# A change to a kernel

A Trainium2 kernel in Tile. Each change is traced through the code before it is run; then its result is given, and at the end why.

## The inputs

From the reference program:

~~~python
D_MODEL = 1024
BATCH = 1
SEQ = 256
DEPTH = 2
N_MEM = 256
HEAD_DIM = 64
MIX_WIDTH = D_MODEL
MEM_HEADS = 4
MEM_WIDTH = MEM_HEADS * HEAD_DIM
MAIN_WIDTH = MIX_WIDTH - MEM_WIDTH
SB_HEADS = MAIN_WIDTH // HEAD_DIM
CONV_WIDTH = 3
D_FF = -(-8 * D_MODEL // (3 * 256)) * 256
N_A_LAYERS = DEPTH // 2
N_B_LAYERS = DEPTH - N_A_LAYERS
BLOCK_Q = 128
EPS = 1e-6
CHUNK = 64
N_META = 16
Q_BLOCK = 128
N_MIXERS = 3
NEG_INF = -1e30
REL_BUCKETS = 32
REL_MAX_DIST = 128
REL_HEADS = 16
D_FF_2 = 2816
A_HEADS = 8
A_HD = 64
A_VD = 2 * A_HD
B_HEADS = 16
B_Q_RANK = 256
B_KV_RANK = 256
B_VD = 64
IDX_HEADS = 8
IDX_DIM = 64
TOPK_MAX = 256
C_Q_HEADS = 16
C_KV_HEADS = 2
C_GROUP = C_Q_HEADS // C_KV_HEADS
C_HD = 64
WINDOW = 128
WINDOW_CHUNKS = -(-WINDOW // CHUNK)
C_BEHIND = WINDOW_CHUNKS * CHUNK
_drawn_inputs = setup_inputs
def setup_inputs(seed=0):
    out = dict(first_inputs(seed))
    for name, value in second_inputs(seed + 1).items():
        if name != "x":
            out[name + "_2"] = value
    return out
def setup_inputs(seed=0):
    import zlib
    import numpy as np
    out = dict(_drawn_inputs(seed))
    spreads = {}
    factors = {'kv_norm': 2.742, 'mem_norm': 5.979, 'b_q_norm_2': 8.0}
    for name, (base, spread) in spreads.items():
        noise = np.random.default_rng([zlib.crc32(name.encode()), seed]).standard_normal(out[name].shape)
        drawn = base * np.exp(spread * noise) if base else spread * noise
        out[name] = __import__('jax').numpy.asarray(drawn.astype(out[name].dtype))
    for name, factor in factors.items():
        out[name] = (out[name] * factor).astype(out[name].dtype)
    return out
~~~

## The kernel

This version passes the check below. Parts that the changes do not touch are left out, as marked.

~~~python
from contextlib import ExitStack
import concourse.bass as bass
import concourse.tile as tile
from concourse import mybir
F32 = mybir.dt.float32
F32R = mybir.dt.float32r
AF = mybir.ActivationFunctionType
ALU = mybir.AluOpType
AX = mybir.AxisListType
PSUM = bass.MemoryType.PSUM
P = 128
S = 256
NM = 16
T = S + NM
D = 1024
KD = 8
# ... lines 17 to 19 left out
PAIRS = 6
EPS = 1e-6
LAM_INIT = 0.8 - 0.6 * 1.0
NBKT = 32
RELW = 2 * T - 1
ROW = RELW + 1
BIG = 1e30
HUGE = 3e38
TOPK = 64
PIECE = 1024
# ... lines 30 to 43 left out
def stream_plan():
    plan = []
    def put(name, n, cols, first=0, piece=PIECE):
        plan.extend((name, i, cols, piece) for i in range(first, first + n))
    def ffn(i):
        put(f"gu{i}", KF, 2048)
        put(f"wd{i}", 11, 2048)
    def wo(i):
        n = len(WO_FIRST[i])
        put(f"wo{i}", 4, 2 * n * P, piece=n * P)
        put(f"wo{i}b", 1, (KD - n) * D, piece=(KD - n) * P)
    put("a_in", 3, 2048)
    put("mkv0", 2, 2048)
    put("a_in", 7, 2048, 3)
    put("mkv1", 2, 2048)
    wo(0)
    ffn(0)
    for name, i in MIX1:
        put(name, 1, 2048, i)
    wo(1)
    ffn(1)
    ffn(2)
    put("aw", 12, 2048)
# ... lines 67 to 79 stand in the diff
class Net:
    def __init__(self, ctx, tc, a, out):
        self.ctx, self.tc, self.nc, self.a, self.out = ctx, tc, tc.nc, a, out
        self.uid = 0
        self.plan = stream_plan()
        self.pieces = [(i, x) for i, (_, _, c, n) in enumerate(self.plan) for x in range(0, c, n)]
        self.nraw, self.look = 3, 4
        self.pos = 0
        self.raws, self.parts = {}, {}
        self.dma_at = self.split_at = 0
    def pool(self, name, bufs=1, space=None, ctx=None, **kw):
        if space is not None:
            kw["space"] = space
        return (ctx or self.ctx).enter_context(self.tc.tile_pool(name=name, bufs=bufs, **kw))
    def nm(self, s):
        self.uid += 1
        return f"{s}_{self.uid}"
    def t(self, pool, shape, tag, dt=F32, bufs=None):
        return pool.tile(shape, dt, tag=tag, name=self.nm(tag), bufs=bufs)
    def banks(self, **tags):
        assert sum(tags.values()) <= 8
        self.psctx.close()
        self.ps = self.pool(self.nm("ps"), 1, PSUM, ctx=self.psctx, reuse_waits="tile")
        self.ps_tags = tags
    def bank(self, tag="mm"):
        return self.ps.tile([P, 512], F32, tag=tag, name=self.nm(tag), bufs=self.ps_tags[tag])
    def _dma(self, upto):
        while self.dma_at < min(upto, len(self.plan)):
            i = self.dma_at
            name, j, c, _ = self.plan[i]
# ... lines 110 to 129 left out
    def take(self, name, k):
        i = self.pos
        chunk = self.pieces[i][0]
        assert self.plan[chunk][0] == name, (self.plan[chunk], name)
        self._split(i + 1)
        self._dma(chunk + self.nraw)
        h, l, c = self.parts.pop(i)
        self.pos += 1
        return tuple(x[:, :c].rearrange("p (k m) -> p k m", k=k) for x in (h, l))
    def ahead(self):
        self._split(self.pos + self.look)
    def mm3(self, out, w, x, first, last, chk=False):
        mm = self.nc.tensor.matmul
        wh, wl = w
        xh, xl = x
        mm(out, wh, xh, start=first, stop=False, skip_group_check=chk)
        mm(out, wh, xl, start=False, stop=False, skip_group_check=chk)
        mm(out, wl, xh, start=False, stop=last, skip_group_check=chk)
    def split_act(self, h, l, src):
        self.nc.scalar.copy(h, src)
        self.nc.vector.tensor_tensor(l, src, h.bitcast(F32), ALU.subtract)
    def split_scaled(self, h, l, src, col):
        self.nc.scalar.activation(h, src, AF.Copy, scale=col)
        self.nc.vector.scalar_tensor_tensor(l, src, col, h.bitcast(F32), ALU.mult, ALU.subtract)
    def g(self, name, i=0, rows=P):
        o = GOFF[name] + i
        return self.gains[:rows, o : o + 1]
    def exp_ln(self):
        self.tc.keep_in_program_order(self.nc.scalar.preload_act_table_set("natural_log_exp_and_others"))
    def rsq(self, out, src, n, tmp=None, pool=False):
# ... lines 160 to 167 stand in the diff
        nc.scalar.activation(t, t, AF.Exp, scale=-0.5)
        if pool:
            tt = nc.gpsimd.tensor_tensor
            tt(u, u, t, ALU.mult)
            tt(u, u, t, ALU.mult)
            tt(u, u, t, ALU.mult)
            nc.vector.scalar_tensor_tensor(out, t, 1.5, u, ALU.mult, ALU.add)
        else:
            stt = nc.vector.scalar_tensor_tensor
            stt(u, src, n * EPS, t, ALU.add, ALU.mult)
            stt(u, u, -0.5 / n, t, ALU.mult, ALU.mult)
            stt(out, u, 1.5, t, ALU.add, ALU.mult)
    def sumsq(self, src, cols, eng=None):
        nc = self.nc
        n = len(src)
        acc = None
        for k in range(n):
            sq = self.t(self.p_ev, [P, T], "sq")
            nc.scalar.activation(sq[:, :cols], src[k], AF.Square)
            if acc is None:
                acc = sq
# ... lines 189 to 198 left out
    def y_tile(self, pool=None, cols=T):
        return tuple(self.t(pool or self.p_x, [P, KD, cols], "x" + c, F32R) for c in "hl")
# ... lines 201 to 205 left out
    def dense(self, name, x, cols, c0=0, first_phase=False, order=None, m_n=2, ps=("mm", "mm")):
        order = order or list(range(KD))
        xs = [(x[0][:, k, c0 : c0 + cols], x[1][:, k, c0 : c0 + cols]) for k in range(KD)]
        ws, banks = [], []
        cut = KD - 1 if first_phase else KD
        for m in range(m_n):
            ws.append(self.take(name, KD))
            banks.append(self.bank(ps[m]))
            self.over_k(banks[m][:, :cols], ws[m], xs, order, 0, cut)
        for m in range(m_n):
            self.over_k(banks[m][:, :cols], ws[m], xs, order, cut, KD)
        return banks
# ... lines 218 to 221 left out
    def token_major(self, name, x, rc, dst):
        ws = [self.take(name, 4) for _ in range(2)]
        for tt in range(2):
# ... lines 225 to 229 left out
            vh, vl = dst(tt)
            self.split_scaled(vh, vl, b[:, :S], rc[:, tt : tt + 1])
    def ffn(self, i, xp, r, cols, res, res_scale):
        nc = self.nc
        with ExitStack() as ctx:
# ... lines 235 to 247 left out
            for j in range(KF):
                banks = self.dense(f"gu{i}", xp, cols, first_phase=j == 0, ps=("mm", "z"))
# ... lines 250 to 271 left out
    def out_proj(self, i, y, cols, res):
        name, first = f"wo{i}", WO_FIRST[i]
        for order in (first, [k for k in range(KD) if k not in first]):
            n = len(order)
            for m in range(KD):
                w = self.take(name, n)
                bank = self.bank()
# ... lines 279 to 283 left out
    def run(self, upto=99):
# ... lines 285 to 288 left out
        self.banks(mm=3, z=3, o=2)
# ... lines 290 to 293 left out
        self.p_sm = self.pool("sm", 4)
# ... lines 295 to 303 left out
        self.ident = const.tile([P, P], F32, name="ident")
        self.ones = const.tile([P, P], F32, name="ones")
# ... lines 306 to 313 left out
        self.one = const.tile([P, 1], F32, name="one")
# ... lines 315 to 354 left out
    def row_scale(self, src, cols):
        ss = self.sumsq(src, cols)
# ... lines 357 to 359 left out
    def block_ffn(self, i, res, cols, gain, scale):
        xp = self.norm_in(res, cols, gain)
        r = self.row_scale(res, cols)
        self.ffn(i, xp, r, cols, res, scale)
    def mem_side(self, i, mx, r_row, r_col, pk, tag):
# ... lines 365 to 367 left out
        banks = self.dense(f"mkv{i}", mx, S)
# ... lines 369 to 373 left out
        vh = self.t(pk, [P, 2, S], tag + "vh", F32R)
        vl = self.t(pk, [P, 2, S], tag + "vl", F32R)
# ... lines 376 to 378 left out
    def pad_pairs(self, vh, vl, src, col, rows=P):
        s4 = src.rearrange("p (a e d) -> p a e d", e=2, d=64)
        for e in range(2):
            o = slice(192 * e, 192 * e + 64)
            if col is None:
                self.split_act(vh[:, :, o], vl[:, :, o], s4[:, :, e])
            else:
                self.split_scaled(vh[:, :, o], vl[:, :, o], s4[:, :, e], col)
    def cols_of(self, r_row, dst):
        b = self.bank("o")
        for tt in range(2):
            self.nc.tensor.transpose(b[:, tt * P : (tt + 1) * P], r_row[:, tt * P : (tt + 1) * P], self.ident)
        self.nc.vector.tensor_copy(dst, b[:, : 2 * P].rearrange("p (a b) -> p a b", a=2)[:, :, 0])
    def mem_pair(self, qm, mk, mv, p, y, pt, nb=2):
# ... lines 393 to 429 left out
    def pair_out(self, y, k, o):
        for e in range(2):
            r = slice(64 * e, 64 * e + 64)
            self.split_act(y[0][r, k, :S], y[1][r, k, :S], o[r, e * S : (e + 1) * S])
# ... lines 434 to 444 left out
    def block1_mix0(self, Xr):
# ... lines 446 to 448 left out
        with ExitStack() as ctx:
            pt = self.pool("mix0", 2, ctx=ctx)
            p1 = self.pool("mix0s", 1, ctx=ctx)
            xp = self.y_tile()
            ss = self.bank("o")
            for k in range(KD):
                self.split_scaled(xp[0][:, k, :S], xp[1][:, k, :S], Xr[k], self.g("mix0", k))
                sq = self.t(pt, [P, S], "sq0", bufs=4)
# ... lines 457 to 460 left out
            qh = self.t(p1, [P, 2, S], "qmh", F32R)
            ql = self.t(p1, [P, 2, S], "qml", F32R)
            banks = self.dense("a_in", xp, S)
# ... lines 464 to 485 left out
            for c in range(1, 10):
# ... lines 487 to 494 left out
                if c == 2:
# ... lines 496 to 500 left out
                    ss = self.sumsq(mems, S)
# ... lines 502 to 511 left out
    def block1_mix1(self, Xr):
        nc = self.nc
        with ExitStack() as ctx:
            pt = self.pool("mix1", 2, ctx=ctx)
            p1 = self.pool("mix1s", 1, ctx=ctx)
# ... lines 517 to 524 left out
            vh = self.t(p1, [P, 2, PAIRS, P], "vh", F32R)
            vl = self.t(p1, [P, 2, PAIRS, P], "vl", F32R)
# ... lines 527 to 531 left out
            def pair(p, q):
                avs = []
                for e in range(2):
                    rows = slice(e * 64, e * 64 + 64)
# ... lines 536 to 548 left out
                    mm = nc.tensor.matmul
# ... lines 550 to 575 left out
            def values(c):
                self.token_major("vsh", xk, rc, lambda tt: tuple(
                    v[:, tt, 2 * c : 2 * c + 2].rearrange("p a b -> p (a b)") for v in (vh, vl)))
                self.ahead()
# ... lines 580 to 606 left out
    def rel_table(self, pool):
# ... lines 608 to 612 left out
        nrb = self.t(pool, [NBKT, 16], "nrb", bufs=1)
        nc.vector.tensor_scalar(nrb, rb, -1.0, None, ALU.mult)
        t = self.rel_t
        for lo, hi in ((0, 512), (512, RELW)):
            b = self.bank("o")
            nc.tensor.matmul(b[:16, : hi - lo], nrb, oh[:, lo:hi], start=True, stop=True)
            nc.vector.tensor_copy(t[:, lo:hi], b[:16, : hi - lo])
        self.scr = self.tc.dram_tile([16, P, ROW], F32, name="scr")
        self.todo = list(range(16))
    def background(self):
        if self.todo:
            h = self.todo.pop(0)
            src = self.rel_t[h : h + 1, None, :].to_broadcast([1, P, RELW])
            self.nc.sync.dma_start(self.scr[h : h + 1, :, :RELW], src)
    def bias_tile(self, pool, h, meta):
        nc = self.nc
        b = self.t(pool, [P, 432], "nb")
        base = self.scr[h : h + 1, 0, 0:1]
        off = base.offset
        jobs = [(P, 127, T, 0), (P, 255, 144, T)] + ([(NM, T - 1, NM, 416)] if meta else [])
        for rows, c, n, at in jobs:
# ... lines 634 to 639 stand in the diff
        Xf = [X[:, k, :] for k in range(KD)]
        ss1 = self.sumsq(Xr, S)
        r1 = self.t(self.p_sm1(), [P, T], "r1")
        nc.vector.memset(r1[:, :NM], 1.0)
        self.rsq(r1[:, NM:], ss1[:, :S], D)
        for k in range(KD):
            nc.scalar.activation(Xr[k], Xr[k], AF.Copy, scale=self.g("fin", k))
        xp = self.norm_in(Xf, T, "l1_0")
        ss2 = self.sumsq(Xf, T)
        R = self.t(self.p_sm1(), [P, T], "R")
        nc.vector.tensor_tensor(R, ss2[:, :T], r1, ALU.mult)
        nc.vector.tensor_tensor(R, R, r1, ALU.mult)
        self.rsq(R, R, D)
        nc.vector.tensor_tensor(R, R, r1, ALU.mult)
        for k in range(KD):
            nc.gpsimd.tensor_tensor(Xr[k], Xr[k], r1[:, NM:], ALU.mult)
        self.ffn(2, xp, R, T, Xf, 0.5)
# ... lines 657 to 660 left out
    def diff_mix(self, X, Xf):
        nc, a = self.nc, self.a
        NH, LAG = 8, 2
        self.banks(mm=2, s=2, t=1, n=1, o=2)
        with ExitStack() as ctx:
            pt = self.pool("dif", 2, ctx=ctx)
            p1 = self.pool("difs", 1, ctx=ctx)
            pb = self.pool("difb", 2 * LAG + 2, ctx=ctx)
            xp = self.norm_in(Xf, T, "lm_0")
            R = self.row_scale(Xf, T)
# ... lines 671 to 690 left out
            def head_norm(x, gcol, tag):
                sq = self.t(pt, [P, T], tag + "sq", bufs=1)
                nc.scalar.activation(sq, x, AF.Square)
                ss = self.bank("n")
# ... lines 695 to 702 left out
            def prep(h):
                xs = []
                for bank in self.dense("aw", xp, T, first_phase=h == 0):
                    x = self.t(pt, [P, T], f"hx{len(xs)}")
                    nc.vector.tensor_tensor(x, bank[:, :T], R, ALU.mult)
                    xs.append(x)
                self.ahead()
                (v,) = self.dense("aw", xp, T, m_n=1)
                vx = self.t(pt, [P, T], "vx", bufs=1)
                nc.scalar.copy(vx, v[:, :T])
                self.ahead()
                nbs = []
                for m in range(2):
                    nb = self.bias_tile(pb, m * NH + h, True)
                    nc.gpsimd.memset(nb[:64, T - 64 : T], BIG)
                    nc.gpsimd.memset(nb[:64, 416 - 64 : 416], BIG)
                    nbs.append(nb)
                qs = head_norm(xs[0], gq, "q")
                ks = head_norm(xs[1], self.g("ak"), "k")
                b = self.bank("n")
                vs = tuple(self.t(pt, [P, 3, P], "v" + c, F32R, bufs=LAG + 1) for c in "hl")
                b3 = b[:, :384].rearrange("p (a b) -> p a b", a=3)
                for i, n in ((0, P), (1, P), (2, NM)):
                    nc.tensor.transpose(b3[:n, i], vx[:, i * P : i * P + n], self.ident)
                for i, n in ((0, P), (1, P), (2, NM)):
                    self.split_scaled(vs[0][:n, i], vs[1][:n, i], b3[:n, i], Rc[:n, i : i + 1])
                return qs, ks, vs, nbs
            def attend(h, qs, ks, vs, nbs):
                pm = []
                for m in range(2):
                    rows = slice(m * 64, m * 64 + 64)
# ... lines 734 to 737 left out
                    L = self.t(pt, [P, 432], f"L{m}")
                    st = self.t(self.p_sm, [P, 6], f"st{m}")
# ... lines 740 to 743 left out
                    for i, (qc, n, at, r) in enumerate(SEGS):
                        nc.scalar.activation(L[:r, at : at + n], L[:r, at : at + n], AF.Exp, scale=-1.0,
                                             bias=st[:r, i : i + 1], accum_out=st[:r, 3 + i : 4 + i])
                    nc.vector.reciprocal(st[:, 3:5], st[:, 3:5])
                    nc.vector.reciprocal(st[:NM, 5:6], st[:NM, 5:6])
                    if m:
                        nc.vector.tensor_scalar(st[:, 3:5], st[:, 3:5], nlam, None, ALU.mult)
                        nc.vector.tensor_scalar(st[:NM, 5:6], st[:NM, 5:6], nlam[:NM], None, ALU.mult)
                    else:
                        for i, (qc, n, at, r) in enumerate(SEGS):
                            c = slice(at, at + n)
                            nc.gpsimd.tensor_tensor(L[:r, c], L[:r, c], st[:r, 3 + i : 4 + i].to_broadcast([r, n]), ALU.mult)
                    pm.append((L, st))
                (L0, s0), (L1, s1) = pm
                for i, (qc, n, at, r) in enumerate(SEGS):
                    c = slice(at, at + n)
                    nc.vector.scalar_tensor_tensor(L0[:r, c], L1[:r, c], s1[:r, 3 + i : 4 + i], L0[:r, c], ALU.mult, ALU.add)
                b1, b2 = self.bank("t"), self.bank("o")
                pT = self.probs_t(L0, pt, b1, b2[:, T:], True)
                o = b2
                self.apply_v(o, NM, pT, lambda i, n: (vs[0][:n, i], vs[1][:n, i]), True, True, meta=True)
                sq = self.t(pt, [P, T], "osq", bufs=1)
                nc.scalar.activation(sq, o[:, :T], AF.Square)
                ss = b1
                nc.tensor.matmul(ss[:, :T], self.ones, sq, start=True, stop=True)
                self.rsq(sq, ss[:, :T], P, tmp=(pt, "o"))
                nc.vector.scalar_tensor_tensor(sq, o[:, :T], gs, sq, ALU.mult, ALU.mult)
# ... lines 771 to 779 stand in the diff
        nc = self.nc
        tr = nc.tensor.transpose
        tr(b1[:, :P], L[:, T : T + P], self.ident)
        tr(b1[:, P : 2 * P], L[:, :P], self.ident)
        tr(b1[:, 2 * P : 3 * P], L[:, P : 2 * P], self.ident)
        tr(b1[:NM, 3 * P : 4 * P], L[:, 2 * P : T], self.ident)
        tr(b2[:NM, :P], L[:, T + P : T + P + NM], self.ident)
        w2 = P
        if meta:
            tr(b2[:NM, P : P + NM], L[:NM, 416:432], self.ident[:NM, :NM])
            w2 += NM
        h1 = self.t(pt, [P, 4 * P], "pTh", F32R)
        l1 = self.t(pt, [P, 4 * P], "pTl", F32R)
        h2 = self.t(pt, [NM, P + NM], "pRh", F32R)
        l2 = self.t(pt, [NM, P + NM], "pRl", F32R)
        self.split_act(h1[:, : 3 * P], l1[:, : 3 * P], b1[:, : 3 * P])
        self.split_act(h1[:NM, 3 * P :], l1[:NM, 3 * P :], b1[:NM, 3 * P :])
        self.split_act(h2[:, :w2], l2[:, :w2], b2[:NM, :w2])
        return (h1, l1), (h2, l2)
    def apply_v(self, o, c0, pT, v, first, last, meta=False):
        (h1, l1), (h2, l2) = pT
        a, b = slice(c0, c0 + P), slice(c0 + P, c0 + 2 * P)
        m = self.mm3
        m(o[:, c0 : c0 + S], v(0, P), (h1[:, :S], l1[:, :S]), first, False, chk=True)
        m(o[:, b], v(1, P), (h1[:, S : S + P], l1[:, S : S + P]), False, False, chk=True)
        m(o[:, b], v(2, NM), (h1[:NM, S + P :], l1[:NM, S + P :]), False, False, chk=True)
        m(o[:, a], v(1, NM), (h2[:, :P], l2[:, :P]), False, last and not meta, chk=True)
        if meta:
# ... lines 808 to 864 stand in the diff
                self.mm3(bw[:8, :S], (w[0][:, k], w[1][:, k]), (xp[0][:, k, NM:], xp[1][:, k, NM:]), k == 0, k == KD - 1)
# ... lines 866 to 876 stand in the diff
                b = self.bank()
                for k in range(2):
                    c = slice(m * P, (m + 1) * P)
# ... lines 880 to 896 stand in the diff
                    else:
# ... lines 898 to 995 stand in the diff
    half, exact = NBKT // 2, NBKT // 4
    rel = np.arange(-(T - 1), T)
    n = np.abs(rel)
    ratio = np.log(np.maximum(n, 1).astype(np.float32) / np.float32(exact)).astype(np.float32)
    large = exact + (ratio / np.float32(math.log(128 / exact)) * np.float32(half - exact)).astype(np.int32)
    large = np.minimum(large, half - 1)
    return np.where(rel > 0, half, 0) + np.where(n < exact, n, large)
def layout(inputs):
    import numpy as np
    x = {k: np.asarray(v) for k, v in inputs.items()}
    f32 = np.float32
    out = {}
    def fm(a):
        t, d = a.shape
        return np.ascontiguousarray(a.T.reshape(d // P, P, t).transpose(1, 0, 2))
# ... lines 1011 to 1013 left out
    def pieces(name, ps, per):
        out[name] = np.stack([np.concatenate(ps[i : i + per], axis=1) for i in range(0, len(ps), per)])
    def chunks(name, w, order=None, width=P, per=2):
        n = w.shape[1] // width
        order = range(n) if order is None else order
        pieces(name, [chunk(w[:, j * width : (j + 1) * width], width) for j in order], per)
    def wo(i, w):
        first = WO_FIRST[i]
        for name, ks, per in ((f"wo{i}", first, 2), (f"wo{i}b", [k for k in range(KD) if k not in first], KD)):
            rows = np.concatenate([w[k * P : (k + 1) * P] for k in ks])
# ... lines 1024 to 1036 left out
    chunks("a_in", a_in, order)
# ... lines 1038 to 1043 left out
        ffn(2 + 2 * i, x["ffn1_wi_2"][i][:, :FF], x["ffn1_wi_2"][i][:, FF:], x["ffn1_wo_2"][i])
        ffn(3 + 2 * i, x["ffn2_wi_2"][i][:, :FF], x["ffn2_wi_2"][i][:, FF:], x["ffn2_wo_2"][i])
        wo(2 + i, x["w_out_2"][i])
    kv = x["w_kv_shared"]
    chunks("ksh", kv[:, :768])
    chunks("vsh", kv[:, 768:], width=2 * P, per=1)
    chunks("b_in", x["b_in"][0])
    order = []
    for h in range(8):
        order += [h, 8 + h, 16 + h]
# ... lines 1054 to 1066 stand in the diff
    qk = x["a_qk_norm_2"][0]
    cols = {
        "mem": col(x["mem_norm"]), "mix0": col(x["mix_norm"][0]), "mix1": col(x["mix_norm"][1]),
        "kv": col(x["kv_norm"]), "ffn0": col(x["ffn_norm"][0]), "ffn1": col(x["ffn_norm"][1]),
        "fin": col(x["final_norm"]),
        "l1_0": col(x["ln_ffn1_2"][0]), "l1_1": col(x["ln_ffn1_2"][1]),
        "lm_0": col(x["ln_mix_2"][0]), "lm_1": col(x["ln_mix_2"][1]),
        "l2_0": col(x["ln_ffn2_2"][0]), "l2_1": col(x["ln_ffn2_2"][1]),
        "conv": np.concatenate([col(x["conv_w"][0][j]) for j in range(3)], axis=1),
        "aq": np.concatenate([qk[0], qk[0]])[:, None], "ak": np.concatenate([qk[1], qk[1]])[:, None],
        "sub": col(x["a_subln_2"][0]),
        "cq": col(x["b_latent_norm_2"][0][0]), "ckv": col(x["b_latent_norm_2"][0][1]),
        "bq": col(x["b_q_norm_2"][0]),
    }
    out["gains"] = np.concatenate([cols[n] for n, _ in GAINS], axis=1)
# ... lines 1082 to 1084 left out
    out["cident"] = np.eye(P, dtype=f32)
    blk = np.zeros((P, P), f32)
    blk[:64, :64] = blk[64:, 64:] = 1
    out["cblk"] = blk
    out["ctri"] = np.where(np.arange(P)[:, None] >= np.arange(P)[None, :], -1, 0).astype(f32)
    oh = np.zeros((NBKT, RELW), f32)
    oh[_rel_buckets(), np.arange(RELW)] = 1
    out["coh"] = oh
    return {k: np.ascontiguousarray(v) for k, v in out.items()}
def build(nc, tc, aps, out, upto=99):
    with ExitStack() as ctx:
        Net(ctx, tc, aps, out).run(upto)
def kernel(**inputs):
    import numpy as _np
    import concourse.bacc as _bacc
    import concourse.tile as _tile
    from concourse import mybir as _mybir
    from concourse.bass_utils import run_bass_kernel_spmd as _run
    lay = layout(inputs)
    nc = _bacc.Bacc("TRN2", target_bir_lowering=False, num_devices=1)
    arrays, aps = {}, {}
    for name, arr in lay.items():
# ... lines 1107 to 1113 stand in the diff
    return _np.ascontiguousarray(got.transpose(2, 1, 0).reshape(1, S, D))
~~~

## The check

Each version is built for the chip and then run in the instruction-level simulator with its race detector on. The run must end, and the outputs must be finite and agree with the reference within bounds. A version can fail by a data race, a semaphore race, a deadlock, NaN or inf, wrong values, a read of memory that it has not written, or a refusal by the build. The simulator fills memory that was never written with NaN and refuses most reads of bytes that still belong to an earlier tile. Tile gives a tile its slot at its first write; tiles of one tag take their slots in the order in which the code first writes them, while other ready work may be reordered; a deadlock over slots is found when the kernel is built.

## Change 1, to the kernel above

~~~diff
--- before.py
+++ after.py
@@ -67,13 +67,17 @@
     wo(2)
     ffn(3)
     ffn(4)
-    put("bw", 2, 2048)
-    put("bw2", 1, 1024)
+    put("bw", 1, 2048)
+    put("bwi", 1, 1024)
     put("bwx", 1, 64)
     put("uqi", 1, 1024)
-    for i in range(4):
+    put("bw2", 1, 2048)
+    put("uq", 1, 1024)
+    put("uv", 1, 512)
+    put("uq", 1, 1024, 1)
+    for i in range(1, 4):
         put("uv", 1, 512, i)
-        put("uq", 1, 2048, i)
+        put("uq", 2, 1024, 2 * i)
     wo(3)
     ffn(5)
     return plan
@@ -160,8 +164,9 @@
         nc = self.nc
         rows, cols = out.shape
         p, tag = tmp or (self.p_ev, "")
-        t = self.t(p, [P, T], tag + "nr", bufs=1)[:rows, :cols]
-        u = self.t(p, [P, T], tag + "nr2", bufs=1)[:rows, :cols]
+        w = cols if tmp else T
+        t = self.t(p, [P, w], tag + "nr", bufs=1)[:rows, :cols]
+        u = self.t(p, [P, w], tag + "nr2", bufs=1)[:rows, :cols]
         nc.scalar.activation(t, src, AF.Ln, scale=1.0 / n, bias=self.eps[:rows])
         if pool:
             nc.scalar.activation(u, src, AF.Identity, scale=-0.5 / n, bias=self.neps[:rows])
@@ -634,6 +639,13 @@
             src = bass.AP(base.tensor, off + c, [[ROW - 1, rows], [1, n]])
             nc.sync.dma_start(b[:rows, at : at + n], src)
         return b
+    def dsa_bias(self, pool, h, W, bufs):
+        b = self.t(pool, [P, W], "nb", bufs=bufs)
+        base = self.scr[h : h + 1, 0, 0:1]
+        for at, c, n in ((0, T - 1, P), (P, T - 1 - NM, NM), (W - T, T - 1 - NM - P, T)):
+            src = bass.AP(base.tensor, base.offset + c, [[ROW - 1, P], [1, n]])
+            self.nc.sync.dma_start(b[:, at : at + n], src)
+        return b
     def boundary_ffn(self, X):
         nc = self.nc
         Xr = [X[:, k, NM:] for k in range(KD)]
@@ -771,9 +783,9 @@
                 self.split_act(y[0][:, h], y[1][:, h], sq)
             st = [prep(h) for h in range(LAG)]
             for h in range(NH):
-                attend(h, *st[h])
                 if h + LAG < NH:
                     st.append(prep(h + LAG))
+                attend(h, *st[h])
             self.out_proj(2, y, T, Xf)
         self.banks(mm=3, z=3, o=2)
     def probs_t(self, L, pt, b1, b2, meta):
@@ -808,57 +820,53 @@
             m(o[:, :NM], v(0, NM), (h2[:, P:], l2[:, P:]), False, last, chk=True)
     def dsa_mix(self, X, Xr, Xf):
         nc, a = self.nc, self.a
+        NH, LAG = 16, 3
+        self.banks(mm=2, s=2, b=1, n=1, o=2)
         with ExitStack() as ctx:
             p1 = self.pool("dsas", 1, ctx=ctx)
             stage = ctx.enter_context(ExitStack())
-            pa = self.pool("dsaa", 1, ctx=stage)
+            pa = self.pool("dsaa", 1, ctx=stage, reuse_waits="tile")
             xp = self.norm_in(Xf, T, "lm_1")
             R = self.row_scale(Xf, T)
             gk = p1.tile([P, 2], F32, name="gk")
             nc.vector.tensor_tensor(gk, self.gains[:, GOFF["ckv"] : GOFF["ckv"] + 2],
                                     self.gains[:, GOFF["bq"] : GOFF["bq"] + 2], ALU.mult)
-            nc.vector.tensor_scalar(gk, gk, -0.0625, None, ALU.mult)
-            def latent(banks, c0, cols):
+            nc.vector.tensor_scalar(gk, gk, -16.0, None, ALU.mult)
+            def latent(banks, c0, cols, pool):
                 xs = []
                 for b in banks:
-                    x = self.t(pa, [P, T], self.nm("lat"))[:, :cols]
+                    x = self.t(pool, [P, T], self.nm("lat"))[:, :cols]
                     nc.vector.tensor_tensor(x, b[:, :cols], R[:, c0:], ALU.mult)
                     xs.append(x)
                 ss = self.sumsq(xs, cols)
-                r = self.t(pa, [P, T], self.nm("latr"))[:, :cols]
+                r = self.t(pool, [P, T], self.nm("latr"))[:, :cols]
                 self.rsq(r, ss[:, :cols], 256)
                 return xs, r
-            def two(name):
-                return (self.t(p1, [P, 2, T], name + "h", F32R), self.t(p1, [P, 2, T], name + "l", F32R))
-            def scaled(dst, k, x, g, r, cols):
+            def two(name, cols):
+                return tuple(self.t(p1, [P, 2, cols], name + c, F32R) for c in "hl")
+            def scaled(dst, k, c0, x, g, r, cols):
                 t = self.t(self.p_ev, [P, T], "ea")[:, :cols]
                 nc.vector.scalar_tensor_tensor(t, x, g, r, ALU.mult, ALU.mult)
-                self.split_act(dst[0][:, k, :cols], dst[1][:, k, :cols], t)
-            cq, ckv, ckg = two("cq"), two("ckv"), two("ckg")
+                self.split_act(dst[0][:, k, c0 : c0 + cols], dst[1][:, k, c0 : c0 + cols], t)
+            cq, ckv, ckg = two("cq", S), two("ckv", 32 + T), two("ckg", P + T)
             bq = self.dense("bw", xp, S, c0=NM, first_phase=True)
             self.ahead()
-            xs, r = latent(bq, NM, S)
+            xs, r = latent(bq, NM, S, pa)
             for k in range(2):
-                scaled(cq, k, xs[k], self.g("cq", k), r, S)
-            bi = self.dense("bw", xp, T)
+                scaled(cq, k, 0, xs[k], self.g("cq", k), r, S)
+            (bi,) = self.dense("bwi", xp, T, m_n=1)
             self.ahead()
             ki = self.t(pa, [P, T], "ki")
-            nc.vector.tensor_tensor(ki, bi[0][:, :T], R, ALU.mult)
+            nc.vector.tensor_tensor(ki, bi[:, :T], R, ALU.mult)
             kq = self.t(pa, [P, T], "kq")
             nc.scalar.activation(kq, ki, AF.Square)
-            ssk = self.bank("o")
+            ssk = self.bank("n")
             nc.tensor.matmul(ssk[:, :T], self.blk, kq, start=True, stop=True)
             self.rsq(kq, ssk[:, :T], 64)
             kih = self.t(pa, [P, T], "kih", F32R)
             kil = self.t(pa, [P, T], "kil", F32R)
             nc.vector.scalar_tensor_tensor(ki, ki, 0.125, kq, ALU.mult, ALU.mult)
             self.split_act(kih, kil, ki)
-            bk = self.dense("bw2", xp, T, m_n=1)
-            self.ahead()
-            xs, r = latent([bi[1], bk[0]], 0, T)
-            for k in range(2):
-                scaled(ckv, k, xs[k], self.g("ckv", k), r, T)
-                scaled(ckg, k, xs[k], gk[:, k : k + 1], r, T)
             w = self.take("bwx", KD)
             bw = self.bank()
             for k in range(KD):
@@ -866,11 +874,6 @@
             self.ahead()
             wi = p1.tile([8, S], F32, name="wi")
             nc.vector.scalar_tensor_tensor(wi, bw[:8, :S], 8.0 ** -0.5, R[:8, NM:], ALU.mult, ALU.mult)
-            bt = self.bank("o")
-            for tt in range(2):
-                nc.tensor.transpose(bt[:, tt * 8 : tt * 8 + 8], wi[:, tt * P : (tt + 1) * P], self.ident[:8, :8])
-            wc = p1.tile([P, 2, 8], F32, name="wc")
-            nc.vector.tensor_copy(wc, bt[:, :16].rearrange("p (a b) -> p a b", a=2))
             qi = (self.t(pa, [P, 4, S], "qih", F32R), self.t(pa, [P, 4, S], "qil", F32R))
             w = self.take("uqi", 2)
             for m in range(4):
@@ -880,17 +883,24 @@
                     self.mm3(b[:, :S], (w[0][:, k, c], w[1][:, k, c]), (cq[0][:, k, :S], cq[1][:, k, :S]), k == 0, k == 1)
                 self.split_act(qi[0][:, m], qi[1][:, m], b[:, :S])
             self.ahead()
-            segs = [(slice(P, S), T, 0, 1), (slice(0, P), NM + P, T, 0)]
-            sc = self.t(pa, [P, 416], "sc")
+            bt = self.bank("n")
+            for tt in range(2):
+                nc.tensor.transpose(bt[:, tt * 8 : tt * 8 + 8], wi[:, tt * P : (tt + 1) * P], self.ident[:8, :8])
+            wc = p1.tile([P, 2, 8], F32, name="wc")
+            nc.vector.tensor_copy(wc, bt[:, :16].rearrange("p (a b) -> p a b", a=2))
+            isegs = [(slice(P, S), T, 0, 1), (slice(0, P), NM + P, T, 0)]
+            W = NM + P + NM + T
+            segs = [(slice(0, P), 0, NM + P, slice(0, NM + P), 0), (slice(P, S), P, T, slice(NM + P + NM, W), 1)]
+            sc = self.t(p1, [P, 416], "sc")
             for h in range(8):
                 rows = slice((h % 2) * 64, (h % 2) * 64 + 64)
-                s = self.bank("o")
-                for qc, n, at, tt in segs:
+                s = self.bank("s")
+                for qc, n, at, tt in isegs:
                     self.mm3(s[:, at : at + n], (qi[0][rows, h // 2, qc], qi[1][rows, h // 2, qc]),
                              (kih[rows, :n], kil[rows, :n]), True, True)
-                rl = self.t(pa, [P, 416], f"rl{h % 2}")
+                rl = self.t(pa, [P, 416], "rl", bufs=2)
                 nc.scalar.activation(rl, s[:, :416], AF.Relu)
-                for qc, n, at, tt in segs:
+                for qc, n, at, tt in isegs:
                     c = slice(at, at + n)
                     if h == 0:
                         nc.vector.tensor_scalar(sc[:, c], rl[:, c], wc[:, tt, h : h + 1], None, ALU.mult)
@@ -898,98 +908,144 @@
                         nc.vector.scalar_tensor_tensor(sc[:, c], rl[:, c], wc[:, tt, h : h + 1], sc[:, c], ALU.mult, ALU.add)
             nc.vector.memset(sc[:64, T - 64 : T], -BIG)
             nc.vector.memset(sc[:64, 416 - 64 : 416], -BIG)
-            wk = self.t(pa, [P, 416], "wk")
-            src = sc
-            for it in range(TOPK // 8):
-                for qc, n, at, tt in segs:
-                    c = slice(at, at + n)
-                    m8 = self.t(self.p_sm, [P, 8], f"m8{tt}")
-                    nc.vector.max(m8, src[:, c])
-                    nc.vector.match_replace(wk[:, c], m8, src[:, c], -HUGE)
-                src = wk
-            msk = self.t(p1, [P, 416], "msk")
-            nc.vector.tensor_tensor(msk, wk, sc, ALU.is_equal)
-            nc.vector.tensor_scalar(msk, msk, BIG, None, ALU.mult)
+            wk = self.t(p1, [P, 416], "wk")
+            msk = self.t(p1, [P, W], "msk")
+            nc.gpsimd.memset(msk[:, NM + P : NM + P + NM], 0.0)
+            def top_rounds(lo, hi):
+                for it in range(lo, hi):
+                    src = wk if it else sc
+                    for qc, n, at, tt in isegs:
+                        c = slice(at, at + n)
+                        m8 = self.t(self.p_sm, [P, 8], f"m8{tt}")
+                        nc.vector.max(m8, src[:, c])
+                        nc.vector.match_replace(wk[:, c], m8, src[:, c], -HUGE)
+            vs = [tuple(self.t(p1, [P, 3, S], f"v{i}{c}", F32R) for c in "hl") for i in range(2)]
+            def values(g):
+                w = self.take("uv", 2)
+                for i, (c0, n) in enumerate(((32 + NM, P), (32 + NM + P, P), (0, 48))):
+                    b = self.bank()
+                    for k in range(2):
+                        c = slice(c0, c0 + n)
+                        self.mm3(b[:n, :S], (ckv[0][:, k, c], ckv[1][:, k, c]), (w[0][:, k], w[1][:, k]), k == 0, k == 1)
+                    vh, vl = vs[g % 2]
+                    self.split_act(vh[:n, i], vl[:n, i], b[:n, :S])
+                self.ahead()
+            y = self.y_tile()
+            wqs, hs = {}, {}
+            def prep(h):
+                if h % 2 == 0:
+                    wqs[0] = self.take("uq", 2)
+                wq = wqs[0]
+                b = self.bank()
+                b3 = b.rearrange("p (a b) -> p a b", a=2)
+                for m in range(2):
+                    c = slice((h % 2) * S + m * P, (h % 2) * S + (m + 1) * P)
+                    for k in range(2):
+                        self.mm3(b3[:, m], (wq[0][:, k, c], wq[1][:, k, c]), (cq[0][:, k], cq[1][:, k]), k == 0, k == 1)
+                if h % 2 == 1:
+                    self.ahead()
+                nb = self.dsa_bias(pt, h, W, LAG + 2)
+                sq = self.t(pt, [P, 2, S], "qsq")
+                nc.scalar.activation(sq, b3, AF.Square)
+                qh = self.t(pt, [P, 2, S], "qh", F32R, bufs=LAG + 1)
+                ql = self.t(pt, [P, 2, S], "ql", F32R, bufs=LAG + 1)
+                self.split_act(qh, ql, b3)
+                ss = self.bank("n")
+                for tt in range(2):
+                    for k in range(2):
+                        nc.tensor.matmul(ss[:, tt : tt + 1], sq[:, k, tt * P : (tt + 1) * P], self.ones[:, :1],
+                                         start=k == 0, stop=k == 1)
+                st = self.t(pt, [P, 8], "qst", bufs=LAG + 2)
+                self.rsq(st[:, 0:2], ss[:, :2], 256, tmp=(pt, "q"))
+                nc.vector.scalar_tensor_tensor(st[:, 2:4], ss[:, :2], 256 * EPS, st[:, 0:2], ALU.add, ALU.mult)
+                nc.vector.tensor_scalar(st[:, 0:2], st[:, 0:2], -1.0 / 256, None, ALU.mult)
+                hs[h] = (qh, ql), nb, st
+            def mask(h):
+                _, nb, st = hs[h]
+                for qc, k0, n, c, tt in segs:
+                    nc.gpsimd.tensor_tensor(nb[:, c], nb[:, c], st[:, 2 + tt : 3 + tt].to_broadcast([P, n]), ALU.mult)
+                    nc.gpsimd.tensor_tensor(nb[:, c], nb[:, c], msk[:, c], ALU.add)
+            os = {}
+            def attend(h):
+                q, nb, st = hs.pop(h)
+                e = h % 2
+                s = self.bank("s")
+                L = Ls[e]
+                for qc, k0, n, c, tt in segs:
+                    for k in range(2):
+                        self.mm3(s[:, c], (q[0][:, k, qc], q[1][:, k, qc]),
+                                 (ckg[0][:, k, k0 : k0 + n], ckg[1][:, k, k0 : k0 + n]), k == 0, k == 1)
+                for qc, k0, n, c, tt in segs:
+                    nc.vector.tensor_tensor_reduce(L[:, c], s[:, c], nb[:, c], 1.0, HUGE, ALU.add, ALU.min, st[:, 4 + tt : 5 + tt])
+                nc.vector.scalar_tensor_tensor(st[:, 4:6], st[:, 4:6], -1.0, st[:, 0:2], ALU.mult, ALU.mult)
+                for qc, k0, n, c, tt in segs:
+                    nc.scalar.activation(L[:, c], L[:, c], AF.Exp, scale=st[:, tt : tt + 1],
+                                         bias=st[:, 4 + tt : 5 + tt], accum_out=st[:, 6 + tt : 7 + tt])
+                nc.vector.reciprocal(st[:, 6:8], st[:, 6:8])
+                for qc, k0, n, c, tt in segs:
+                    nc.vector.tensor_scalar(L[:, c], L[:, c], st[:, 6 + tt : 7 + tt], None, ALU.mult)
+                b = self.bank("b")
+                M = slice(3 * P, 4 * P)
+                tr = nc.tensor.transpose
+                tr(b[:, :P], L[:, :P], self.ident)
+                tr(b[:, P : 2 * P], L[:, W - S : W - P], self.ident)
+                tr(b[:, 2 * P : 3 * P], L[:, W - P :], self.ident)
+                tr(b[:48, M], L[:, P : P + 48], self.ident)
+                ph = self.t(pt, [P, 4 * P], "ph", F32R)
+                pl = self.t(pt, [P, 4 * P], "pl", F32R)
+                self.split_act(ph[:, : 3 * P], pl[:, : 3 * P], b[:, : 3 * P])
+                self.split_act(ph[:48, M], pl[:48, M], b[:48, M])
+                if not e:
+                    os[0] = self.bank("o")
+                o = os[0]
+                vh, vl = vs[h // 4 % 2]
+                vc = slice(h // 2 % 2 * P, h // 2 % 2 * P + P)
+                q0, q1 = slice(e * S, e * S + P), slice(e * S + P, e * S + 2 * P)
+                for oc, rows, i, pc in ((slice(e * S, e * S + S), slice(0, P), 0, slice(0, S)),
+                                        (q1, slice(0, P), 1, slice(S, S + P)),
+                                        (q0, slice(0, NM), 2, M), (q1, slice(32, 32 + NM), 2, M)):
+                    self.mm3(o[:, oc], (vh[rows, i, vc], vl[rows, i, vc]), (ph[rows, pc], pl[rows, pc]),
+                             e == 0 and i == 0, e == 1 and rows.start == 32, chk=True)
+                if e:
+                    self.pair_out(y, h // 2, o)
             stage.close()
             pt = self.pool("dsa", 2, ctx=ctx, reuse_waits="tile")
-            pb = self.pool("dsab", 3, ctx=ctx, reuse_waits="tile")
-            VN = 3
-            vs = []
+            Ls = [self.t(pt, [P, W], f"L{e}", bufs=1) for e in range(2)]
+            for L in Ls:
+                nc.gpsimd.memset(L[:, P + NM : P + 2 * NM], 0.0)
+            top_rounds(0, 2)
+            bk = self.dense("bw2", xp, T)
+            self.ahead()
+            xs, r = latent(bk, 0, T, p1)
+            for k in range(2):
+                scaled(ckg, k, P, xs[k], gk[:, k : k + 1], r, T)
+                scaled(ckv, k, 32, xs[k], self.g("ckv", k), r, T)
             for i in range(2):
-                vs.append([self.t(pt, [P, VN, 2, 2 * P], f"v{c}", F32R) for c in "hl"])
-                for v in vs[i]:
-                    nc.gpsimd.memset(v.bitcast(F32), 0.0)
-            def values(g):
-                w = self.take("uv", 2)
-                for i, n in ((0, P), (1, P), (2, NM)):
-                    b = self.bank()
-                    for k in range(2):
-                        c = slice(i * P, i * P + n)
-                        self.mm3(b[:n, :S], (ckv[0][:, k, c], ckv[1][:, k, c]), (w[0][:, k], w[1][:, k]), k == 0, k == 1)
-                    vh, vl = vs[g % 2]
-                    self.pad_pairs(vh[:n, i], vl[:n, i], b[:n, :S], None)
-                self.ahead()
-            y = self.y_tile()
-            def prep(h, wq, cc):
-                qx = self.t(pt, [P, 2, S], "qx")
-                st = self.t(self.p_sm, [P, 2], "qst")
-                for tt in range(2):
-                    b = self.bank()
-                    for k in range(2):
-                        c = slice(tt * P, (tt + 1) * P)
-                        self.mm3(b[:, :S], (cq[0][:, k, c], cq[1][:, k, c]), (wq[0][:, k, cc], wq[1][:, k, cc]), k == 0, k == 1)
-                    nc.scalar.activation(qx[:, tt], b[:, :S], AF.Square, accum_out=st[:, tt : tt + 1])
-                    self.rsq(st[:, tt : tt + 1], st[:, tt : tt + 1], 256)
-                    nc.vector.tensor_scalar(qx[:, tt], b[:, :S], st[:, tt : tt + 1], None, ALU.mult)
-                b = self.bank("o")
-                b3 = b.rearrange("p (a b) -> p a b", a=2)
-                for k in range(2):
-                    for tt in range(2):
-                        nc.tensor.transpose(b3[:, k, tt * P : (tt + 1) * P], qx[:, tt, k * P : (k + 1) * P], self.ident)
-                q = (self.t(pt, [P, 2, S], "qh", F32R), self.t(pt, [P, 2, S], "ql", F32R))
-                self.split_act(q[0], q[1], b3)
-                nb = self.bias_tile(pb, h, False)
-                nc.gpsimd.tensor_tensor(nb[:, :416], nb[:, :416], msk, ALU.add)
-                return q, nb
-            def attend(h, q, nb, o):
-                s = self.bank("o")
-                for qc, n, at, tt in segs:
-                    for k in range(2):
-                        self.mm3(s[:, at : at + n], (q[0][:, k, qc], q[1][:, k, qc]),
-                                 (ckg[0][:, k, :n], ckg[1][:, k, :n]), k == 0, k == 1)
-                L = self.t(pt, [P, 416], "L")
-                st = self.t(self.p_sm, [P, 4], "dst")
-                for i, (qc, n, at, tt) in enumerate(segs):
-                    c = slice(at, at + n)
-                    nc.vector.tensor_tensor_reduce(L[:, c], s[:, c], nb[:, c], 1.0, HUGE, ALU.add, ALU.min, st[:, i : i + 1])
-                    nc.scalar.activation(L[:, c], L[:, c], AF.Exp, scale=-1.0, bias=st[:, i : i + 1], accum_out=st[:, 2 + i : 3 + i])
-                nc.vector.reciprocal(st[:, 2:4], st[:, 2:4])
-                for i, (qc, n, at, tt) in enumerate(segs):
-                    c = slice(at, at + n)
-                    nc.vector.tensor_scalar(L[:, c], L[:, c], st[:, 2 + i : 3 + i], None, ALU.mult)
-                pT = self.probs_t(L, pt, self.bank("o"), self.bank("o"), False)
-                e = h % 2
-                vh, vl = vs[h // 4 % 2]
-                vv = lambda i, n: tuple(v[:n, i, h // 2 % 2, e * P : (e + 1) * P] for v in (vh, vl))
-                self.apply_v(o, 0, pT, vv, e == 0, e == 1)
-                if e:
-                    self.split_act(y[0][:, h // 2, :S], y[1][:, h // 2, :S], o[:, :S])
-            st = {}
-            o = None
-            for h in range(16):
-                if h % 4 == 0:
-                    values(h // 4)
-                if h % 2 == 0:
-                    wq = self.take("uq", 2)
-                st[h] = prep(h, wq, slice((h % 2) * S, (h % 2 + 1) * S))
-                if h % 2 == 1:
-                    self.ahead()
-                if h:
-                    if h % 2 == 1:
-                        o = self.bank("o")
-                    attend(h - 1, *st.pop(h - 1), o)
-            attend(15, *st.pop(15), o)
+                nc.gpsimd.tensor_copy(ckg[i][:, :, :P], ckg[i][:, :, P + NM : P + NM + P])
+                nc.gpsimd.tensor_copy(ckv[i][:, :, :32], ckv[i][:, :, 32:64])
+            top_rounds(2, 3)
+            prep(0)
+            top_rounds(3, 5)
+            prep(1)
+            top_rounds(5, 7)
+            values(0)
+            top_rounds(7, 8)
+            for to, fr, n in ((0, T + NM, P), (P, T, NM), (W - T, 0, T)):
+                nc.vector.tensor_tensor(msk[:, to : to + n], wk[:, fr : fr + n], sc[:, fr : fr + n], ALU.is_equal)
+            nc.vector.tensor_scalar(msk, msk, BIG, None, ALU.mult)
+            for h in range(2):
+                mask(h)
+            prep(2)
+            mask(2)
+            for h in range(NH):
+                if h % 4 == 1 and h // 4 < 3:
+                    values(h // 4 + 1)
+                if h + LAG < NH:
+                    prep(h + LAG)
+                    mask(h + LAG)
+                attend(h)
             self.out_proj(3, y, S, Xr)
+        self.banks(mm=3, z=3, o=2)
 def _rel_buckets():
     import math
     import numpy as np
@@ -1054,13 +1110,13 @@
     chunks("aw", x["a_w_in_2"][0], order)
     bw = x["b_w_in_2"][0]
     cq, ckv, ki, wx = bw[:, :256], bw[:, 256:512], bw[:, 512:576], bw[:, 576:584]
-    bw = np.concatenate([cq, ki, ki, ckv], axis=1)
-    chunks("bw", bw[:, : 4 * P])
-    chunks("bw2", bw[:, 4 * P :], per=1)
+    chunks("bw", cq)
+    chunks("bwi", np.concatenate([ki, ki], axis=1), per=1)
+    chunks("bw2", ckv)
     out["bwx"] = chunk(np.ascontiguousarray(wx), 8)[None]
     uq = x["b_w_uq_2"][0]
     chunks("uqi", uq[:, 4096:], width=512, per=1)
-    chunks("uq", uq[:, :4096], width=512)
+    chunks("uq", uq[:, :4096], width=512, per=1)
     chunks("uv", x["b_w_uv_2"][0].transpose(1, 0, 2).reshape(256, D), width=256, per=1)
     def col(v):
         return v.reshape(-1, P).T
@@ -1107,7 +1163,7 @@
         arrays[f"in_{name}_dram"] = arr
         aps[name] = nc.dram_tensor(f"in_{name}_dram", arr.shape, _mybir.dt.from_np(arr.dtype), kind="ExternalInput").ap()
     out = nc.dram_tensor("out_0_dram", (P, KD, S), F32, kind="ExternalOutput").ap()
-    with _tile.TileContext(nc) as tc:
+    with _tile.TileContext(nc, schedule_with_timeline_sim=True) as tc:
         build(nc, tc, aps, out)
     r = _run(nc, [arrays], core_ids=[0])
     got = r.results[0]["out_0_dram"]
~~~

### Trace

1. Hunks in order.
- `stream_plan`: new order bw, bwi, bwx, uqi, bw2, uq0, uv0, uq1, then (uv i, uq 2i, 2i+1).
- `rsq`: temporaries are `cols` wide when `tmp` is given.
- New `dsa_bias`: tile "nb" [P, W], three DMAs from `scr`.
- `diff_mix`: `prep(h+LAG)` now precedes `attend(h)`; tags of `pt` and `pb`, banks n, o.
- `dsa_mix`: banks mm=2, s=2, b=1, n=1, o=2; `gk` factor -16; `ckv` 304 wide, `ckg` 400 wide; W = 432; new `prep`, `mask`, `attend`, `values`, LAG 3.
- `layout`: bw, bwi, bw2 split, uq with `per=1`.
- `TileContext` gains a scheduling flag.

2. Weight stream. A piece is at most 1024 columns. The `take` sequence is bw ×2, bwi, bwx, uqi, bw2 ×2, `prep(0)` uq0, `values(0)` uv0, `prep(2)` uq1. In the loop, h=1: uv1, then `prep(4)` uq2; h=3: uq3; h=5: uv2, uq4; h=7: uq5; h=9: uv3, uq6; h=11: uq7. This equals the plan, so the name assert holds. Shapes: a uq chunk of width 512 with K=256 is 1024 columns, read as [P,2,512]; the largest slice in `prep` ends at 256+256 = 512. `wq` is kept across the take of uv (h=1: uv1 is taken before uq2, after `prep(3)` at h=0 finished with uq1), so no old piece is read behind a newer one's reuse.

3. `diff_mix` reorder, bias tiles. `pb` has 2·2+2 = 6 slots. `prep(0..2)` write 6 tiles before `attend(0)`; `prep(3)` comes after `attend(0)` has read two. Six suffice. `vs` has `bufs=LAG + 1` = 3: heads 0, 1, 2 are live at `attend(0)`, and `prep(3)` follows it. Three suffice as well.

4. `diff_mix` reorder, `qs` and `ks`. Three heads' outputs of `head_norm` are now live at once, where two were before. If those tiles have the pool's default 2 slots, head 2's first write waits for `attend(0)`'s reads. The allocation stands in lines 695 to 702, which are left out. The neighbours `vs` (LAG+1) and `pb` (2·LAG+2) are sized for three live heads. Would two slots close a cycle? Before its q/k write `prep(2)` holds bank "n" and mm banks; `attend(0)` uses s, t, o, `L`, `p_sm` and `tmp=(pt, "o")`, which are other tags, and the scheduler may move it ahead. The printed lines show no cycle.

5. `dsa_mix` slots. "nb" has 5 slots; live at most are heads h..h+3, four. "qh"/"ql" have 4: `prep(h+3)` writes the fourth while h is unread, and `prep(h+4)` follows `attend(h)`. "qst" has 5. `vs[g % 2]`: `values(1)` at h=1 writes `vs[1]`; `values(2)` at h=5 overwrites `vs[0]`, last read by `attend(3)`; `values(3)` at h=9 overwrites `vs[1]`, last read by `attend(7)`. Head 15 reads `vs[3 % 2]`, filled at h=9. Banks sum to 8; `o` lives over one pair and is drained by `pair_out`. `pt` is a closure name bound after `stage.close()` and before the first `prep`.

6. PSUM groups sharing a bank. In `prep`, `b3[:, 0]` completes over k=0,1 before `b3[:, 1]` starts. The Trainium skill, page "PSUM — Partial Sum Buffer", says a starting matmul clears the written-bits of the bank but leaves data, so the finished half survives. The same holds for `ss` columns 0, 1 and for the two segments of `s`. In `attend`, only e=0, i=0 starts, writing columns 0..255 and clearing all bits. Head e=1 first writes 256..511 with bits clear, so it overwrites; later terms add. All outputs span 128 partitions.

7. Row tiles into `o`. The third term uses `slice(0, NM)`, the fourth `slice(32, 32 + NM)`: stationary `vh[32:48]`, moving `ph[32:48]`. The Trainium skill, page "TensorE: Matmul & The Clock Gate", says the row position follows the operands' start partition, at 0/32/64/96; 32 is allowed and both operands agree. But the two terms sit in different row groups, K=16 each, issued back to back, and both write bank `o`, all four quadrants, columns q0 and q1. The Trainium skill's PSUM page says different row tiles must not access one bank at the same time, that software has to synchronise them, and that a different address in the same bank and quadrant still collides. Tile orders two TensorE instructions by queue only. Matmuls start in program order, yet distinct row groups run concurrently. Is there a wait between term three's last `mm` and term four's first? Both read `ph[:48, M]`/`pl[:48, M]`, written by one `split_act`, and the same `vs` pair, so term four needs nothing that term three has not already waited on. No line separates them: rows 0..31 and rows 32..63 write one bank unordered, first at h=0.

8. Unwritten reads. `L`: segments cover 0..143 and 160..431, the `memset` 144..159. The transpose of `L[:, 128:176]` gives rows 0..15 tile-0 meta, 16..31 zeros, 32..47 tile-1 meta; all written. `ckg` 128..399 by `scaled`, 0..127 copied from 144..271. `ckv` 32..303 by `scaled`, 0..31 copied from 32..63, so `values` i=2 yields meta values in rows 0..15 (from 32..47) and rows 32..47. `msk`: 0..127, 128..143, 160..431 by `is_equal`, the gap by `memset`, before the full-width multiply. `nb` has an unwritten gap 144..159, and `mask` and `attend` touch only the segments.

9. Bias indices. With step ROW−1, row p reads table index c+j−p. Tile-0 query p sits at 16+p, real key j at 16+j: index 271+j−p, c = T−1. Meta keys: c = 255. Tile 1: query 144+p, c = 127, top index 127+271 = 398 < 543. Lowest index 0. In range and matching.

10. Arithmetic. rs is the query's inverse rms. `L` = −16·q·k + (−bias)·`st[2:4]` + mask, with `st[2:4]` = (ss+256·eps)·rs = 256/rs. The Exp scale −rs/256 gives rs·q·k/16 + bias, the old 0.0625 factor. The bias term is min·(−1)·(−rs/256), cancelling at the minimum. A masked 1e30 times a negative scale gives exp → 0. Top-k runs rounds 0..7, as before; the `sc` memsets at 208..271 and 352..415 map to `msk` 368..431 and 64..127.

11. Operands and space. GpSimd touches only SBUF. Its `tensor_copy` moves F32R to F32R without the bitcast the removed `memset` used; the Trainium skill does not say whether that is accepted. `ss` matmuls are plain fp32 with one column. The removed `vs` held 4×6 KiB; the new ones 4×3 KiB; the full sum cannot be formed from the printed lines.

12. Weighing. Steps 2, 5, 6, 8, 9 and 10 close. Build-time risks (step 4 slots, step 11 dtype and space) would come first but rest on nothing printed. The fault that follows from printed lines is step 7: two row tiles writing bank `o` with no wait, on every head. The forecast is a PSUM bank conflict reported as a race in `attend(0)` of `dsa_mix`.

Verdict before the run: it fails with a data race (chance of passing: 30 in 100).

### Result

The version failed with a data race.

~~~text
PsumBankConflict: PSUM bank conflict (core 0): PE WRITE(o_2652_17689) and the earlier PE WRITE(o_2652_17689) both use PSUM bank 1, partitions 0-31, and nothing orders them: the earlier instruction is PE instruction #11339 and engine PE is only synchronized with PE instructions through #11322. PSUM collision: two Tensor Engine matmuls from different row tiles (stationary operands at SBUF partitions 0 and 32, tiling mode 32x128) write the same PSUM bank quadrant (partitions 0-127 and 0-127) without ordering. The PE array runs different row tiles of one tiling mode concurrently; on trn2 this is NRT error 1004 (PSUM_COLLISION) at 4 or more fp32 columns per matmul and silently wrong sums at 1-2 columns.
Prior Instruction I-17698 :  PE Matmult out=[dt.float32@o_2652_17689_set:[[512, 128], [1, 128]]] in=[dt.float32r@ph_2650_17683_set+384:[[512, 16], [1, 128]], dt.float32r@v0l_2554_17278_set+512:[[768, 16], [1, 128]]] start_tensor_calc=False stop_tensor_calc=False tile_size=(32, 128) tile_position=(0, 0) 
Current Instruction I-17699 :  PE Matmult out=[dt.float32@o_2652_17689_set+128:[[512, 128], [1, 128]]] in=[dt.float32r@ph_2650_17683_set+16768:[[512, 16], [1, 128]], dt.float32r@v0h_2553_17277_set+25088:[[768, 16], [1, 128]]] start_tensor_calc=False stop_tensor_calc=False tile_size=(32, 128) tile_position=(32, 0) 
~~~

## Trying a fix

Step 7 of the trace found it: bank `o_2652_17689` is the `o` of `attend(0)`, I-17698 at row tile (0, 0) is the last matmul of the `slice(0, NM)` term, and I-17699 at (32, 0) is the first of the `slice(32, 32 + NM)` term. Both meta terms need one row tile.

~~~diff
--- before.py
+++ after.py
@@ -946,5 +946,5 @@
                     self.ahead()
                 nb = self.dsa_bias(pt, h, W, LAG + 2)
-                sq = self.t(pt, [P, 2, S], "qsq")
+                sq = self.t(pt, [P, 2, S], "qsq", bufs=1)
                 nc.scalar.activation(sq, b3, AF.Square)
                 qh = self.t(pt, [P, 2, S], "qh", F32R, bufs=LAG + 1)
@@ -991,9 +991,13 @@
                 tr(b[:, P : 2 * P], L[:, W - S : W - P], self.ident)
                 tr(b[:, 2 * P : 3 * P], L[:, W - P :], self.ident)
-                tr(b[:48, M], L[:, P : P + 48], self.ident)
+                tr(b[:NM, M], L[:, P : P + NM], self.ident)
+                tr(s[:NM, :P], L[:, W - T : W - T + NM], self.ident)
                 ph = self.t(pt, [P, 4 * P], "ph", F32R)
                 pl = self.t(pt, [P, 4 * P], "pl", F32R)
                 self.split_act(ph[:, : 3 * P], pl[:, : 3 * P], b[:, : 3 * P])
-                self.split_act(ph[:48, M], pl[:48, M], b[:48, M])
+                self.split_act(ph[:NM, M], pl[:NM, M], b[:NM, M])
+                p01 = (ph, pl)
+                pm1 = tuple(self.t(pt, [NM, P], "pm" + c, F32R) for c in "hl")
+                self.split_act(pm1[0], pm1[1], s[:NM, :P])
                 if not e:
                     os[0] = self.bank("o")
@@ -1002,9 +1006,10 @@
                 vc = slice(h // 2 % 2 * P, h // 2 % 2 * P + P)
                 q0, q1 = slice(e * S, e * S + P), slice(e * S + P, e * S + 2 * P)
-                for oc, rows, i, pc in ((slice(e * S, e * S + S), slice(0, P), 0, slice(0, S)),
-                                        (q1, slice(0, P), 1, slice(S, S + P)),
-                                        (q0, slice(0, NM), 2, M), (q1, slice(32, 32 + NM), 2, M)):
-                    self.mm3(o[:, oc], (vh[rows, i, vc], vl[rows, i, vc]), (ph[rows, pc], pl[rows, pc]),
-                             e == 0 and i == 0, e == 1 and rows.start == 32, chk=True)
+                for oc, rows, i, x, pc in ((slice(e * S, e * S + S), slice(0, P), 0, p01, slice(0, S)),
+                                           (q1, slice(0, P), 1, p01, slice(S, S + P)),
+                                           (q0, slice(0, NM), 2, p01, M),
+                                           (q1, slice(0, NM), 2, pm1, slice(0, P))):
+                    self.mm3(o[:, oc], (vh[rows, i, vc], vl[rows, i, vc]), (x[0][rows, pc], x[1][rows, pc]),
+                             e == 0 and i == 0, e == 1 and x is pm1, chk=True)
                 if e:
                     self.pair_out(y, h // 2, o)
~~~

Both meta terms now take stationary and moving rows 0 to 15, so every 16-row matmul into `o` uses row tile (0, 0). The second transpose lands in `s`, whose scores are already read into `L`. The new tiles add 2 KiB per partition and `qsq` with one slot gives 2 KiB back. The head pair keeps one clearing matmul. Later faults hidden behind this one, in wrong values or left-out lines, are the main risk. Chance of passing: 80 in 100.

The patched version passed the check.

The run confirms that the version passes with both meta terms on row tile (0, 0); the patched version was not run on a chip. The patch cures the fault. It gives up overlap: with one `qsq` slot the Square of the next `prep` waits for the `ss` matmuls of the one before, and each `s` bank stays held until the `pm` split. The change from two slots to one was not tested alone. The `L` gap memset and rows 16 to 47 of the third value block are now leftovers; rows 0 to 15 of that block are still read.

## Why change 1 failed

The rule stands in the message and in the Trainium skill, page "PSUM — Partial Sum Buffer": different row tiles of one tiling mode must not write one bank quadrant unsynchronised, even at disjoint columns. The old `apply_v` started every operand at partition 0, so its matmuls never met as different row tiles. The fault is one of the chip too: for 4 or more fp32 columns per matmul, here 128, the message gives error 1004 (not run).

The trace in hindsight. Step 7 decided it, and it holds. Step 4 rested on left-out lines of `head_norm`; step 2's closing claim on weight-slot reuse rested on the unprinted `_split`; step 11 left the F32R `tensor_copy` on GpSimd and the space total open. The failing run reached `attend`, so the build accepted slots, dtype and space. The patched version leaves the arithmetic of steps 9 and 10 and the `tensor_copy` unchanged, and its pass settles them for the simulator only. The trace named no second fault, and the run showed none.

To carry over. When a change gives small-K matmuls operands that start at partition 32, 64 or 96, list the matmuls of the same tiling mode with another start partition. If they write the same PSUM bank and quadrant, even at disjoint columns, look for the wait between them, since queue order does not separate row tiles.
